# A change to a kernel

A Trainium2 kernel in raw Bass. Each change is traced through the code before it is run; then its result is given, and at the end why.

## The inputs

From the reference program:

~~~python
D_MODEL = 1024
BATCH = 1
SEQ = 512
DEPTH = 2
CHUNK = 64
N_MEM = 256
RMS_EPS = 1e-6
S5_WIDTH = D_MODEL // 2
S5_GROUP = 16
S5_GROUPS = S5_WIDTH // S5_GROUP
S5_STATE = 64
S5_DT_MIN = 0.001
S5_DT_MAX = 0.1
GDN_HEAD_DIM = 128
GDN_WIDTH = D_MODEL // 2
GDN_HEADS = GDN_WIDTH // GDN_HEAD_DIM
GDN_CONV = 4
GDN_DT_MIN = 0.001
GDN_DT_MAX = 0.1
AB_IN = S5_WIDTH + 4 * GDN_WIDTH + 2 * GDN_HEADS
CA_HEADS = 16
CA_HEAD_DIM = D_MODEL // CA_HEADS
CA_LEFT_CHUNKS = 8
CA_BAND = (CA_LEFT_CHUNKS + 1) * CHUNK
MAX_REL_DIST = 128
XA_HEADS = 4
XA_HEAD_DIM = D_MODEL // XA_HEADS
FFN_HIDDEN = -(-8 * D_MODEL // (3 * 256)) * 256
N_EVEN = (DEPTH + 1) // 2
N_ODD = DEPTH // 2
kernel_name = "hybrid_s5_deltanet_chunkattn_encoder"
F32 = jnp.float32
~~~

The reference program's inputs, by name, type and shape:

~~~text
x: float32 [1, 512, 1024]
mem: float32 [1, 256, 1024]
ab_norm_g: float32 [1, 1024]
ab_w_in: float32 [1, 1024, 2568]
ab_w_out: float32 [1, 1024, 1024]
s5_a_re: float32 [1, 32, 64]
s5_a_im: float32 [1, 32, 64]
s5_log_dt: float32 [1, 32]
s5_b_re: float32 [1, 32, 64, 16]
s5_b_im: float32 [1, 32, 64, 16]
s5_c_re: float32 [1, 32, 16, 64]
s5_c_im: float32 [1, 32, 16, 64]
s5_d: float32 [1, 32, 16]
s5_w_glu: float32 [1, 512, 512]
s5_b_glu: float32 [1, 512]
gdn_conv_w: float32 [1, 4, 1536]
gdn_a_log: float32 [1, 4]
gdn_dt_bias: float32 [1, 4]
gdn_out_norm_g: float32 [1, 128]
c_norm_g: float32 [1, 1024]
c_w_qkv: float32 [1, 1024, 3072]
c_w_out: float32 [1, 1024, 1024]
c_q_norm_g: float32 [1, 64]
c_k_norm_g: float32 [1, 64]
c_rel_bias: float32 [1, 16, 257]
mem_norm_g: float32 [1024]
xa_norm_g: float32 [2, 1024]
xa_w_q: float32 [2, 1024, 1024]
xa_w_kv: float32 [2, 1024, 2048]
xa_w_out: float32 [2, 1024, 1024]
xa_q_norm_g: float32 [2, 256]
xa_k_norm_g: float32 [2, 256]
f_norm_g: float32 [2, 1024]
f_w_gate: float32 [2, 1024, 2816]
f_w_up: float32 [2, 1024, 2816]
f_w_down: float32 [2, 2816, 1024]
~~~

## The kernel

This version passes the check below. Parts that the changes do not touch are left out, as marked.

~~~python
# ... lines 1 to 4 stand in the diff
F32R = mybir.dt.float32r
ALU = mybir.AluOpType
ACT = mybir.ActivationFunctionType
AX = mybir.AxisListType.X
P = 128
D = 1024
SEQ = 512
N_MEM = 256
DEPTH = 2
KT = D // P
TT = SEQ // P
MT = N_MEM // P
CHUNK = 64
# ... lines 18 to 26 left out
GH = 4
GD = 128
# ... lines 29 to 36 left out
BAND_W = SEQ
LEVELS = 5
BAND_E = BAND_W + P - 1
# ... lines 40 to 50 left out
CON = {n: i * P for i, n in enumerate(["ident", "same", "first", "second"])}
CON.update({n: 4 * P + i * CHUNK for i, n in enumerate(["inc", "neg", "m1", "m2", "m3", "m4", "m5", "m6", "one"])})
N_CON = 4 * P + 9 * CHUNK
TOP = 53120
LINE = 64
# ... lines 56 to 61 stand in the diff
        def tensor_at(name, at, dtype, *shape):
            assert at % 8 == 0
            with nc.sbuf_tensor(f"below_{name}", [P, at], F32), nc.sbuf_tensor(name, [P, *shape], dtype) as v:
                return v[(slice(None),) * (1 + len(shape))]
        def rounded(name, at, *shape):
            return tensor_at(name, at, F32R, *shape)
# ... lines 68 to 71 left out
        sb = tensor_at("sb", SB0, F32, TOP - SB0)
        ps = ctx.enter_context(nc.psum_tensor("ps", [P, 8, 512], F32))
# ... lines 74 to 81 left out
        SERIES = {"norm": ("n0", "m", "x0", "f0", "c", "x1", "f1"), "back": ("mo", "kv0", "xq0", "xo0", "d0", "ca", "co", "kv1", "xq1", "xo1", "d1")}
        GOES_ON = {**{f"bias_in{i}": (f"x_tile{i}", 16) for i in range(TT)},
                   "glu_landed": ("wab_in", 16), "g_v": ("u_s", 8),
                   "cat_hi": ("go_sq", TT), "cat_lo": ("go_n", TT), "mem_kept": ("cat_s5", 1),
# ... lines 86 to 92 stand in the diff
                if tail == "mm":
                    return {"kv": 4 * (MT - 1), "ca": 6 * (TT - 1), "d": 2 * TT - 1}.get(tag.rstrip("01"), 2 * (TT - 1))
                return 2 * TT if tail == "x" and tag.rstrip("01") in ("mo", "xo", "d", "co") else None
            n = MT if tag == "m" else TT
            return {"sq": 2 * n, "sum": 1, "root": 1, "rinv": 1, "hv": n,
                    "turned": KT, "outa": KT, "outv": KT}.get(tail)
        def named(name):
            if name in GOES_ON:
                return GOES_ON[name]
            head, _, tail = name.partition("_")
# ... lines 103 to 110 left out
        def sem(name):
            name = named(name)[0]
            if name not in sems:
                sems[name] = ctx.enter_context(nc.semaphore(name))
            return sems[name]
        def reg(at, *shape):
            n = 1
            for s in shape:
                n *= s
            v = sb[:, at - SB0:at - SB0 + n]
            if len(shape) == 2:
                v = v.rearrange("p (a b) -> p a b", a=shape[0])
            if len(shape) == 3:
                v = v.rearrange("p (a b c) -> p a b c", a=shape[0], b=shape[1])
            if len(shape) == 4:
                v = v.rearrange("p (a b c d) -> p a b c d", a=shape[0], b=shape[1], c=shape[2])
            return v
# ... lines 128 to 140 left out
        ss2 = fixed(2, TT)
# ... lines 142 to 145 left out
        rms_m = fixed(3, MT)
# ... lines 147 to 150 left out
        base = fixed.at
        assert base % LINE == 0
        def pcol(name, i=0):
            return par[:, PAR[name][0] + i:PAR[name][0] + i + 1]
        def pcols(name):
            return par[:, PAR[name][0]:PAR[name][0] + PAR[name][1]]
        def ccol(name):
            return con[:, CON[name]:CON[name] + (CHUNK if CON[name] >= 4 * P else P)]
        CHUNKS = (slice(0, CHUNK), slice(CHUNK, P))
        ident = ccol("ident")
# ... lines 161 to 214 left out
        arena = base + (KT + 3 * GH + GH + KT) * SEQ
# ... lines 216 to 234 left out
        split = {"a": 0, "v": 0}
# ... lines 236 to 255 left out
        def of(pair, *at):
            if len(pair) == 4:
                pair, at = pair[2 * (at[0] // 4):2 * (at[0] // 4) + 2], (at[0] % 4, *at[1:])
            return tuple(v[(slice(None), *at)] for v in pair)
        def bc(ap, axis, n):
            v = ap.unsqueeze(axis)
            shape = list(v.shape)
            shape[axis] = n
            return v.broadcast_to(shape)
        count = {}
        def after(name, n):
            return n + named(name)[1]
        def link(eng, ins, name):
            ins.then_inc(sem(name), 1)
            name = named(name)[0]
            count[name] = count.get(name, 0) + 1
            eng.wait_ge(sem(name), count[name])
# ... lines 273 to 291 left out
            a.activation(nrm[:, 1, 0:n], nrm[:, 0, 0:n], ACT.Sqrt, bias=pcol("eps"), scale=1.0 / D).then_inc(sem(f"{t}_root"), 1)
# ... lines 293 to 311 left out
            link(v, v.tensor_scalar(eps_row, nrm[:, 0, :], EPS / D, EPS * EPS, ALU.mult, ALU.add), "dve_step")
# ... lines 313 to 332 left out
            a.activation(warm, pcol("one"), ACT.Sqrt).then_inc(sem("act_warm"), 1)
# ... lines 334 to 336 left out
        def squares_act(a, t, x, junk, dst, ready=None, halves=(0, 1)):
            for half in halves:
                if half == 1:
                    sqrt_table(a)
                for i in range(x.shape[1]):
                    if t == "n0":
                        a.wait_ge(sem(f"x_tile{i}"), 16)
                    if ready is not None:
                        a.wait_ge(sem(ready), after(ready, half * x.shape[1] + i + 1))
                    n = half * x.shape[1] + i
                    if n >= 2:
                        a.wait_ge(sem(f"{t}_sq"), after(f"{t}_sq", n - 1))
                    a.activation(junk[:, (n % 2) * 512:(n % 2 + 1) * 512], x[:, i, half * 512:(half + 1) * 512], ACT.Square,
                                      accum_out=dst[:, half, i:i + 1]).then_inc(sem(f"{t}_sq"), 1)
            if halves[-1] == 1:
                a.wait_ge(sem(f"{t}_sq"), after(f"{t}_sq", 2 * x.shape[1]))
        def ready_T(pe, t, k):
            pe.wait_ge(sem(f"{t}_outv"), after(f"{t}_outv", k + 1))
        def rows_pe(pe, t, name, srcT, tiles, bank, ready=None, bank_free=None, between=None, mid=None):
# ... lines 356 to 389 left out
        catT = mix(KT, SEQ)
        qkvT = mix(3 * GH, SEQ)
# ... lines 392 to 397 left out
        x0 = reg(base, TT, D)
# ... lines 399 to 423 left out
        hg = reg(arena + 7680 + 4096, 4, SEQ)
# ... lines 425 to 446 left out
                    pe.wait_ge(sem("conv"), n - 7)
# ... lines 448 to 464 left out
            link(v, v.tensor_scalar(y, b, pcol("conv", 3 * 12 + n), None, ALU.mult), "dve_step")
            for s in (1, 2, 3):
                ins = v.scalar_tensor_tensor(y[:, s:SEQ], b[:, 0:SEQ - s], pcol("conv", (3 - s) * 12 + n),
                                             y[:, s:SEQ], ALU.mult, ALU.add)
# ... lines 469 to 471 left out
                    ins.then_inc(sem("conv"), 1)
        def silu_act(a, n):
            a.wait_ge(sem("conv"), n + 1)
# ... lines 475 to 491 left out
            pe.wait_ge(sem("logit_rows"), after("logit_rows", 1))
            for i in range(TT):
                ins = pe.transpose(ps[:, 7, i * 4 * GH:(i + 1) * 4 * GH], logit_rows[:, i * P:(i + 1) * P], ident[0:4 * GH, 0:4 * GH])
            ins.then_inc(sem("logit_turned"), 1)
# ... lines 496 to 505 left out
            a.wait_ge(sem("s5_arg"), 1)
# ... lines 507 to 511 left out
        def s5_params_pool(g):
            ch = "s5_pool"
            a_re, a_im = pcols("a_re"), pcols("a_im")
            g.wait_ge(sem("s5_dt"), 1)
# ... lines 516 to 519 left out
            src = sm["th"]
            for c in PI_PARTS:
                link(g, g.tensor_scalar(sm["t"], sm["n"], c, None, ALU.mult), ch)
                link(g, g.tensor_tensor(sm["r"], src, sm["t"], ALU.subtract), ch)
                src = sm["r"]
            link(g, g.tensor_scalar(sm["r"], sm["r"], 3.1415925, -3.1415925, ALU.min, ALU.max), "s5_arg")
            g.wait_ge(sem("s5_fn"), 4)
# ... lines 527 to 538 left out
            g.wait_ge(sem("s5_rd"), 1)
# ... lines 540 to 556 left out
            one = (sm["cs"][:, S5_G:S5_COLS], sm["sn"][:, S5_G:S5_COLS])
# ... lines 558 to 588 left out
            link(v, v.tensor_tensor(V_re, cr, vr, ALU.mult), "dve_step")
            link(v, v.tensor_tensor(t1, ci, vi, ALU.mult), "dve_step")
# ... lines 591 to 599 left out
            v.wait_ge(sem("s5_den"), 1)
            v.reciprocal(sm["rd"], sm["den"]).then_inc(sem("s5_rd"), 1)
        def s5_g_dve(v, n):
# ... lines 603 to 606 left out
            gs = slice(8 * n, 8 * n + 8)
# ... lines 608 to 612 left out
            link(v, v.tensor_tensor(t, hi, bc(B2[:, gs, :], 2, 8), ALU.mult), "dve_step")
# ... lines 614 to 617 left out
        def s5_tables_pe(pe):
            pe.wait_ge(sem("s5_g"), 5)
            for s in range(10):
# ... lines 621 to 624 left out
                bank = ps[:, 4 + s % 3, :]
# ... lines 626 to 671 left out
        def s5_states_pe(pe):
            pe.wait_ge(sem("s5_copied"), 10)
            pe.wait_ge(sem("gcum"), 1)
            pe.wait_ge(sem("decays"), 3)
# ... lines 676 to 730 left out
        def s5_y_evac(eng, b):
            dst = yS[0:S5_C].rearrange("p i (g two c) -> p i g two c", two=2, c=S5_CH)[:, :, 4 * (b % 4):4 * (b % 4) + 4, b // 4, :]
            return dst, ps[0:S5_C, b, :].rearrange("p (g i c) -> p i g c", g=4, i=8)
        def s5_out_act(a):
            for b in range(4):
                a.wait_ge(sem("s5_y"), b + 1)
                a.activation(*s5_y_evac(a, b), ACT.Copy).then_inc(sem("y_a"), 1)
# ... lines 738 to 741 left out
        def s5_back_pe(pe):
            for f in range(4):
                pe.wait_ge(sem("y_a"), after("y_a", f + 1))
                pe.wait_ge(sem("y_v"), after("y_v", f + 1))
                for i in range(8):
                    ins = pe.transpose(ps[:, f, (7 - i) * S5_C:(8 - i) * S5_C], yS[0:S5_C, i, f * P:(f + 1) * P], ident[0:S5_C, 0:S5_C])
                ins.then_inc(sem("s5_yt"), 1)
        def s5_glu_dve(v):
# ... lines 750 to 761 stand in the diff
                a.activation(hg[:, f, :], yP[:, f, :], ACT.Gelu_apprx_tanh).then_inc(sem("gelu_s"), 1)
        def s5_gated_act(a):
            for f in range(4):
# ... lines 765 to 768 left out
                a.activation(sg[:, f, :], ps[:, 4 + f, :], ACT.Sigmoid, bias=pcol("b_glu", f)).then_inc(sem("glu_s"), 1)
        def s5_glu_pe(pe):
            w = full(take(pe, "glu"), 4)
            for f in range(4):
                for k in range(4):
                    if f == 0:
                        pe.wait_ge(sem("gelu_s"), k + 1)
                    ins = pe.matmul(ps[:, 4 + f, :], w[:, k, f * P:(f + 1) * P], hg[:, k, :], start=(k == 0), stop=(k == 3))
                if f < 3:
                    ins.then_inc(sem("glu_mm"), 1)
# ... lines 779 to 799 stand in the diff
        def small(*shape):
            n = 1
            for c in shape:
                n *= c
            v = memT.rearrange("p k n -> p (k n)")[:, small_at[0]:small_at[0] + n]
            small_at[0] += n
            return v.rearrange("p (a b) -> p a b", a=shape[0]) if len(shape) == 2 else v
        gs = {n: small(TT, GH) for n in "z az e1 l1 sp g eb beta gc tail gamma ss_o r_o".split()}
# ... lines 808 to 813 stand in the diff
        logit_rows = reg(base + 1024, SEQ)[0:4 * GH]
        def logits_rows_dve(v):
            v.wait_ge(sem("logit_mm"), 1)
            v.tensor_copy(logit_rows, ps[0:4 * GH, 7, :]).then_inc(sem("logit_rows"), 1)
        def logits_dve(v):
            v.wait_ge(sem("logit_turned"), after("logit_turned", 1))
            b = ps[:, 7, 0:TT * 16].rearrange("p (i a n) -> p i a n", i=TT, a=2)
            link(v, v.tensor_copy(logits, b[:, :, 0, :]), "dve_step")
            v.tensor_tensor(logits, logits, b[:, :, 1, :], ALU.add).then_inc(sem("logit"), 1)
        def gates_dve(v):
            ch = "dve_step"
            link(v, v.tensor_copy(lg, logits), ch)
            link(v, v.tensor_tensor(gs["z"], lg[:, :, 0:GH], bc(pcols("dt_bias"), 1, TT), ALU.add), ch)
            link(v, v.tensor_scalar(gs["az"], gs["z"], -1.0, None, ALU.mult), ch)
            link(v, v.tensor_tensor(gs["az"], gs["az"], gs["z"], ALU.max), "gate_in")
            v.wait_ge(sem("gate_fn"), 3)
            link(v, v.scalar_tensor_tensor(gs["sp"], gs["z"], 0.0, gs["l1"], ALU.max, ALU.add), ch)
            link(v, v.tensor_tensor(gs["sp"], gs["sp"], bc(ea, 1, TT), ALU.mult), ch)
            link(v, v.tensor_scalar(gs["g"], gs["sp"], -1.0, None, ALU.mult), "g_ready")
            link(v, v.tensor_scalar(gs["eb"], gs["eb"], 1.0, None, ALU.add), ch)
            link(v, v.reciprocal(gs["beta"], gs["eb"]), ch)
# ... lines 835 to 837 left out
            link(v, v.tensor_copy(gs["gc"].rearrange("p a b -> p (a b)"), ps[:, 7, 0:16]), ch)
            link(v, v.tensor_tensor(gs["tail"].rearrange("p a b -> p (a b)"), ps[:, 7, 16:32],
                                    gs["gc"].rearrange("p a b -> p (a b)"), ALU.subtract), "gcum")
        def gates_act(a):
            a.wait_ge(sem("gate_in"), 1)
            link(a, a.activation(gs["e1"], gs["az"], ACT.Exp, scale=-1.0), "act_step")
            a.activation(gs["l1"], gs["e1"], ACT.Ln, bias=pcol("one")).then_inc(sem("gate_fn"), 1)
            a.activation(gs["eb"], lg[:, :, GH:2 * GH], ACT.Exp, scale=-1.0).then_inc(sem("gate_fn"), 1)
            a.activation(ea, pcols("a_log"), ACT.Exp).then_inc(sem("gate_fn"), 1)
        def gates_decays_act(a):
            a.wait_ge(sem("gcum"), 1)
            a.activation(gs["gamma"], gs["gc"], ACT.Exp).then_inc(sem("decays"), 1)
            a.activation(gs["tail"], gs["tail"], ACT.Exp).then_inc(sem("decays"), 1)
            a.activation(dec.rearrange("p a b -> p (a b)"), ps[:, 7, 32:64], ACT.Exp).then_inc(sem("decays"), 1)
        def gates_pe(pe):
            pe.wait_ge(sem("g_ready"), 1)
            g = gs["g"].rearrange("p a b -> p (a b)")
            for r in CHUNKS:
                pe.matmul(ps[r, 7, 0:16], ccol("inc")[r], g[r], start=True, stop=True)
# ... lines 857 to 958 stand in the diff
            for l in range(LEVELS):
                for i in range(TT):
                    if l == 0:
                        g.wait_ge(sem("g_u"), TT)
                    else:
# ... lines 964 to 970 stand in the diff
                    pe.wait_ge(sem("sv_t0"), i - 1)
                for h in range(GH):
                    for r in CHUNKS:
                        ins = pe.matmul(ps[r, i % 2, h * CHUNK:(h + 1) * CHUNK], U_m[r, i, h, :], ccol("one")[r], start=True, stop=True)
# ... lines 975 to 1006 left out
        def solve_act(a):
            for i in range(TT):
                a.wait_ge(sem("sv_tr"), i + 1)
                a.activation(flat3(T_m[:, i]), ps[:, i % 2, 0:SOLVE_W], ACT.Copy).then_inc(sem("sv_t0"), 1)
            for n in range(LEVELS * TT):
# ... lines 1012 to 1014 left out
                a.activation(flat3(Y_m[:, n % TT]), ps[:, n % 2, 0:SOLVE_W], ACT.Copy).then_inc(sem("sv_yc"), 1)
        def solve_dve(v):
            for n in range(LEVELS * TT):
# ... lines 1018 to 1021 left out
                v.tensor_tensor(flat3(U_m[:, i]), flat3(U_m[:, i]), ps[:, 2 + n % 3, 0:SOLVE_W], ALU.subtract).then_inc(sem("sv_u"), 1)
                if n < (LEVELS - 1) * TT:
                    v.tensor_tensor(flat3(T_m[:, i]), flat3(T_m[:, i]), ps[:, 5 + n % 3, 0:SOLVE_W], ALU.subtract).then_inc(sem("sv_t"), 1)
# ... lines 1025 to 1040 left out
        def uw_act(a):
            for i in range(TT):
                a.wait_ge(sem("uw"), 2 * i + 1)
                for n, r in enumerate(CHUNKS):
                    a.activation(flat3(u_n[r, i]), ps[r, 4 * (i % 2) + n, :], ACT.Copy).then_inc(sem("u_c"), 1)
        def uw_dve(v):
            v.memset(state, 0.0).then_inc(sem("s_new"), 1)
            for i in range(TT):
                v.wait_ge(sem("uw"), 2 * i + 2)
                v.tensor_copy(wk_T[:, i].rearrange("p h (c t) -> p c h t", c=2),
                              ps[:, 4 * (i % 2) + 2:4 * (i % 2) + 4, 0:SOLVE_W].rearrange("p c (h t) -> p c h t", h=GH)).then_inc(sem("wk_c"), 1)
# ... lines 1052 to 1074 left out
        def rec_dve(v):
            for c in range(NCH):
# ... lines 1077 to 1082 left out
                v.tensor_tensor(w_c[r, c % 2, :], flat3(u_n[r, i]), ps[r, c % 2, :], ALU.subtract).then_inc(sem("r_w"), 1)
                v.wait_ge(sem("r_kw"), c + 1)
                v.wait_ge(sem("s_new"), 1 + GH * c)
                for h in range(GH):
                    v.scalar_tensor_tensor(state[:, h, :], state[:, h, :], dec[:, c % 2, i * GH + h:i * GH + h + 1],
                                                ps[:, 4 + c % 2, h * P:(h + 1) * P], ALU.mult, ALU.add).then_inc(sem("s_new"), 1)
                if c % 2 == 1 and c >= 3:
                    gout_sums(v, (c - 3) // 2)
        def rec_act(a):
            for c in range(NCH):
                i, r = c // 2, slice(64 * (c % 2), 64 * (c % 2) + 64)
                a.wait_ge(sem("r_om"), c + 1)
                a.activation(flat3(o_t[r, i]), ps[r, 2 + c % 2, :], ACT.Copy).then_inc(sem("r_o"), 1)
                if c % 2 == 1:
                    a.wait_ge(sem("r_o"), c + 1)
                    a.activation(o_sq[:, i], o_t[:, i], ACT.Square).then_inc(sem("go_sq"), 1)
        def gout_act(a):
            sqrt_table(a)
            a.wait_ge(sem("go_ss"), 4)
            a.activation(gs["r_o"], gs["ss_o"], ACT.Sqrt, bias=pcol("eps"), scale=1.0 / GD).then_inc(sem("go_rt"), 1)
        def gout_sums(v, i):
            v.wait_ge(sem("go_sq"), i + 1)
            v.tensor_reduce(gs["ss_o"][:, i, :], o_sq[:, i], AX, ALU.add).then_inc(sem("go_ss"), 1)
        def gout_dve(v):
# ... lines 1107 to 1109 left out
            for i in range(TT):
                v.tensor_tensor(o_t[:, i], o_t[:, i], bc(gs["r_o"][:, i, :], 2, GD), ALU.mult).then_inc(sem("go_n"), 1)
            for h in range(GH):
                v.wait_ge(sem("go_tr"), h + 1)
                v.scalar_tensor_tensor(cat_f[:, h, :], ps[:, 4 + h, :], pcol("gdn_g"), gateT[:, h, :], ALU.mult, ALU.mult).then_inc(sem("gdn_done"), 1)
# ... lines 1115 to 1121 stand in the diff
            for h in range(GH):
                a.wait_ge(sem("gdn_done"), h + 1)
                a.activation(cat[2][:, h, :], cat_f[:, h, :], ACT.Copy).then_inc(sem("cat_hi"), 1)
        def gout_lo(v, h):
            v.wait_ge(sem("cat_hi"), after("cat_hi", h + 1))
            v.tensor_tensor(cat[3][:, h, :], cat_f[:, h, :], cat[2][:, h, :].bitcast(F32), ALU.subtract).then_inc(sem("cat_lo"), 1)
        def abo_pool(g):
            g.wait_ge(sem("uw"), 2 * TT)
# ... lines 1130 to 1135 stand in the diff
            pe.wait_ge(sem("s_new"), 1 + GH * NCH)
            pe.wait_ge(sem("go_n"), TT)
            for h in range(GH):
                for i in range(TT):
# ... lines 1140 to 1147 stand in the diff
        hT = (rounded("h_hi", low.at, KT, SEQ), rounded("h_lo", low.at + 4096, KT, SEQ))
        high_a = high(4096)
        high_b = high(4096)
# ... lines 1151 to 1153 left out
        at_b, at_c, at_d, at_e, at_f = (arena + 4096 * n for n in range(1, 6))
# ... lines 1155 to 1159 left out
        mem_T = (rounded("mem_hi", at_b, KT, N_MEM), rounded("mem_lo", at_b + 2048, KT, N_MEM))
        mem_T1 = (rounded("mem1_hi", at_e, KT, N_MEM), rounded("mem1_lo", at_e + 2048, KT, N_MEM))
        oT = (rounded("o_hi", arena, KT, SEQ), rounded("o_lo", at_c, KT, SEQ))
# ... lines 1163 to 1168 stand in the diff
        pT_x = [reg(at_e + 2048 + 1024 * n, MT, SEQ) for n in range(2)]
        mem_x = rows(high_a, MT)
        xs = Space(at_f + 2048 + 1200, at_f + 4096)
# ... lines 1172 to 1176 left out
        def mem_keep_pool(g):
            g.wait_ge(sem("m_outv"), after("m_outv", KT))
            g.tensor_tensor(memT, mem_T[0].bitcast(F32), mem_T[1].bitcast(F32), ALU.add).then_inc(sem("mem_kept"), 1)
        def mem_split_act(a):
            a.wait_ge(sem("mem_kept"), after("mem_kept", 1))
            a.wait_ge(sem("c_o"), CH // 2)
            a.activation(mem_T1[0], memT, ACT.Copy).then_inc(sem("mem_hi"), 1)
        def mem_split_dve(v):
            v.wait_ge(sem("mem_hi"), 1)
            v.tensor_tensor(mem_T1[1], memT, mem_T1[0].bitcast(F32), ALU.subtract).then_inc(sem("mem_lo"), 1)
        def mem_sp(sp):
            sp.wait_ge(sem("uw"), 2 * TT)
            sp.dma_start(mem_x, A["mem"].rearrange("(i p) n -> p i n", p=P)).then_inc(sem("mem_in"), 16)
# ... lines 1190 to 1195 left out
        def kv_act(a, l):
# ... lines 1197 to 1209 left out
            a.activation(kr, kss, ACT.Sqrt, bias=pcol("eps"), scale=1.0 / XD).then_inc(sem(f"{t}_rt"), 1)
            pieces_hi(a, f"kv{l}3_1")
            for i in range(MT):
                kv_wait(a, l, 2, i)
                a.activation(xv[:, i, 0:512], ps[:, 4 + i, :], ACT.Copy).then_inc(sem(f"{t}_v"), 1)
            pieces_hi(a, f"kv{l}3_1", 1)
            for i in range(MT):
                kv_wait(a, l, 3, i)
                a.activation(xv[:, i, 512:1024], ps[:, 6 + i, :], ACT.Copy).then_inc(sem(f"{t}_v"), 1)
        def kv_turned_act(a, l):
            t = f"kv{l}"
            for k in range(4):
                a.wait_ge(sem(f"{t}_turned"), after(f"{t}_turned", k // 2 * 2 + 2))
                a.activation(xk_T[:, k, :], ps[:, k // 2, k % 2 * N_MEM:(k % 2 + 1) * N_MEM], ACT.Copy,
                             scale=pcol(f"xk_g{l}", k % 2)).then_inc(sem(f"{t}_kTa"), 1)
        def kv_dve(v, l):
# ... lines 1226 to 1229 left out
            for j in range(2):
                for i in range(MT):
                    v.tensor_tensor(xk_rows[:, i, j * 512:(j + 1) * 512].rearrange("p (h n) -> p h n", h=2),
                                         ps[:, 2 * j + i, :].rearrange("p (h n) -> p h n", h=2),
                                         bc(kr[:, i, 2 * j:2 * j + 2], 2, XD), ALU.mult).then_inc(sem(f"{t}_k"), 1)
# ... lines 1235 to 1264 left out
        def xq_act(a, l):
            t = f"xq{l}"
            a.wait_ge(sem("eps_rows"), after("eps_rows", 3 * l + 1))
            for j in range(2):
                pieces_hi(a, f"xq{l}1_1", j)
                sqrt_table(a)
                for i in range(TT):
# ... lines 1272 to 1279 left out
                    a.activation(qr[:, i, 2 * j:2 * j + 2], qss[:, i, 2 * j:2 * j + 2], ACT.Sqrt,
                                 bias=eps_q[:, i:i + 1]).then_inc(sem(f"{t}_rt"), 1)
# ... lines 1282 to 1334 left out
        def xa_act(a, l):
            t = f"xa{l}"
            def exps(h):
# ... lines 1338 to 1340 left out
                for i in range(TT):
                    a.activation(p_x[h % 2][:, i, :], ps[:, 2 * (h % 2) + i // 2, (i % 2) * 256:(i % 2) * 256 + 256], ACT.Exp,
                                      bias=nmax[:, h % 2, i:i + 1], accum_out=psum_x[:, h % 2, i:i + 1]).then_inc(sem(f"{t}_exp"), 1)
# ... lines 1344 to 1461 left out
        def ffn_up_pool(g, l):
            g.memset(spare[:, 1:2], 0.0).then_inc(sem(f"f{l}_alo"), 2)
            with g.Fori(0, FT // 2) as j:
                for s in range(2):
                    at = bass.ds(j * (2 * SEQ) + s * SEQ, SEQ)
# ... lines 1467 to 1516 left out
        CA_TRI = P * TT * (TT + 1) // 2
        def p_c(m, e, i):
            at = base + (2 * (m % 2) + e) * CA_TRI + P * (i * (i + 1) // 2)
            return reg(at, (i + 1) * P)
        def pT_c(e, s):
            at = base + (4 + e) * CA_TRI + P * (s * TT - s * (s - 1) // 2)
            return reg(at, (TT - s) * P)
        def ca_score(i, e):
            bank, c0 = {3: (0, 0), 2: (2, 0), 0: (2, 3 * P), 1: (0, 0)}[i]
# ... lines 1526 to 1554 left out
        def ca_proj_dve(v):
            link(v, v.tensor_scalar(cq_scaled, pcol("cq_g"), CD ** -0.5, None, ALU.mult), "c_scale")
            for n in range(16):
# ... lines 1558 to 1563 left out
                dst = (q_rows if n < 8 else ck_rows)[:, n % 4, (n // 4 % 2) * 512:(n // 4 % 2 + 1) * 512]
# ... lines 1565 to 1577 left out
        def ca_turn_evac(eng, act):
            for m in range(0 if act else 1, 16, 2):
                eng.wait_ge(sem("ca_turned"), m + 1)
                dst, src = (cqT if m < 8 else ckT)[:, m % 8, :], ps[:, m % 8, :]
                if m < 8:
                    dst, src = dst.rearrange("p (i n) -> p i n", i=TT), src.rearrange("p (i n) -> p i n", i=TT)[:, :, ::-1]
# ... lines 1584 to 1626 left out
        def ca_copy(eng, m, n):
# ... lines 1628 to 1632 left out
            dst, src = pT_c(e, s), ps[:, 4 + g % 3, s * P:SEQ]
# ... lines 1634 to 1645 left out
        def ca_sp(sp, h):
# ... lines 1647 to 1651 left out
            src = bass.AP(e.tensor, h * BAND_E, [[1, P], [1, BAND_W]])
# ... lines 1653 to 1674 left out
        def ca_dve(v):
# ... lines 1676 to 1687 left out
            def out_lo(m):
                v.wait_ge(sem("c_oc"), m + 1)
                v.tensor_tensor(c_oT[1][:, m, :].rearrange("p (i n) -> p i n", i=TT),
                                ps[:, 7, :].rearrange("p (i n) -> p i n", i=TT)[:, :, ::-1],
                                c_oT[0][:, m, :].bitcast(F32).rearrange("p (i n) -> p i n", i=TT), ALU.subtract).then_inc(sem("c_ol"), 1)
            def rescale(m, e):
                v.wait_ge(sem("c_exp"), 8 * m + 4 * e + 4)
                v.reciprocal(c_rec[:, m % 2, e], c_sum[:, m % 2, e]).then_inc(sem("c_rec"), 1)
# ... lines 1696 to 1724 left out
        def load_panel(sp, name):
# ... lines 1726 to 1732 left out
            for dst, src in panels[n][1]:
                if name in whole_slot:
                    sp.dma_start(dst(slots[whole_slot[name]]), src).then_inc(sem(f"{name}_landed"), 16)
                else:
                    sp.dma_start(dst(raw[n % 2]), src).then_inc(slot_landed[n % 2], 16)
# ... lines 1738 to 1744 left out
        def _(sp):
            for i in range(TT):
                sp.dma_start(x0[:, i, :], A["x"][i * P:(i + 1) * P, :]).then_inc(sem(f"x_tile{i}"), 16)
# ... lines 1748 to 1772 left out
        def _(pe):
            pe.wait_ge(sem("con_in"), 16)
            norm_pe(pe, "n0", x0, h0)
            for p in range(4):
# ... lines 1777 to 1782 stand in the diff
            s5_tm_pe(pe)
# ... lines 1784 to 1797 stand in the diff
            def cat_ready(k):
                if k == 0:
                    pe.wait_ge(sem("r_o"), NCH)
# ... lines 1801 to 1805 left out
            pe.wait_ge(sem("mo_x"), after("mo_x", 8))
# ... lines 1807 to 1829 left out
        def _(a):
# ... lines 1831 to 1834 left out
            a.activation(w_ab_split[:, :, 0, :], w_ab, ACT.Copy).then_inc(sem("wab_hi"), 1)
# ... lines 1836 to 1839 left out
            for n in range(12, 16):
                pieces_hi(a, *ab_ahead(n))
# ... lines 1842 to 1862 stand in the diff
            rec_act(a)
# ... lines 1864 to 1874 stand in the diff
                        pieces_hi(a, "cao1_1", half)
                        squares_act(a, "x1", x, sq_junk, ss2, "co_x", (half,))
# ... lines 1877 to 1908 left out
        def _(v):
# ... lines 1910 to 1914 left out
            v.tensor_tensor(w_ab_split[:, :, 1, :], w_ab, w_ab_split[:, :, 0, :].bitcast(F32), ALU.subtract).then_inc(sem("wab_lo"), 1)
# ... lines 1916 to 1920 left out
                    s5_rd_dve(v)
                if n >= 8:
                    s5_g_dve(v, n - 8)
# ... lines 1924 to 1942 stand in the diff
            gout_dve(v)
            split["v"] = where["abo1_0"]
            norm_rows_dve(v, "m", mem_x, mem_x, rms_m)
# ... lines 1946 to 1948 left out
            for l in range(DEPTH):
# ... lines 1950 to 1975 left out
                if l == 0:
# ... lines 1977 to 1981 left out
                    outproj_dve(v, "co", cao, x)
        @block.gpsimd
        def _(g):
# ... lines 1985 to 1990 stand in the diff
            mem_keep_pool(g)
            ffn_up_pool(g, 0)
            ca_pool(g)
# ... lines 1994 to 2020 left out
    for name, (at, n) in PAR.items():
# ... lines 2022 to 2055 left out
~~~

## The check

Each version is built for the chip and then run in the instruction-level simulator with its race detector on. The run must end, and the outputs must be finite and agree with the reference within bounds. A version can fail by a data race, a semaphore race, a deadlock, NaN or inf, wrong values, a read of memory that it has not written, or a refusal by the build. The simulator fills memory that was never written with NaN and refuses most reads of bytes that still belong to an earlier tile.

## Change 1, to the kernel above

~~~diff
--- before.py
+++ after.py
@@ -1,4 +1,5 @@
 from contextlib import ExitStack
+import math
 import concourse.bass as bass
 from concourse import mybir
 F32 = mybir.dt.float32
@@ -56,6 +57,7 @@
 TWO_PI = 6.283185307179586
 PI_PARTS = (6.28125, 0.0019353071693331003, 1.0253114e-11)
 ROUND = 12582912.0
+LN_QSCALE = -0.5 * math.log(GD)
 def build_program(nc, A):
     ctx = ExitStack()
     with ctx:
@@ -86,7 +88,7 @@
                    "f_gate": ("sv_y", LEVELS * TT), "f_rmm": ("r_kw", NCH), "f_rbc": ("r_om", NCH), "eps_rows": ("sv_d", LEVELS * TT),
                    "c_pv2": ("sv_u", LEVELS * TT),
                    "c_mask": ("sv_mask", LEVELS * TT), "c_rec": ("sv_yc", LEVELS * TT),
-                   "logit_rows": ("s5_dt", 1), "logit_turned": ("s5_rd", 1),
+                   "s5_gate": ("s5_fn", 4), "g_roots": ("s5_den", 1), "g_coef": ("s5_arg", 1), "logit_rows": ("s5_dt", 1), "logit_turned": ("s5_rd", 1),
                    "s5_pad": ("conv", 12), "y_v": ("conv", 20), "y_a": ("u_s", 4)}
         def in_series(what, tail, tag):
             if what == "back":
@@ -750,12 +752,12 @@
             for f in range(4):
                 v.wait_ge(sem("s5_yt"), f + 1)
                 v.scalar_tensor_tensor(yP[:, f, :], uP[:, f, :], pcol("s5_d", f), ps[:, f, :], ALU.mult, ALU.add).then_inc(sem("y_d"), 1)
-        def s5_gated_dve(v):
+        def s5_gated_pool(g):
             for f in range(4):
-                v.wait_ge(sem("glu_s"), f + 1)
-                v.tensor_tensor(catT[:, f, :].rearrange("p (c l) -> p l c", l=8),
+                g.wait_ge(sem("glu_s"), f + 1)
+                g.tensor_tensor(catT[:, f, :].rearrange("p (c l) -> p l c", l=8),
                                      sg[:, f, :].rearrange("p (l c) -> p l c", l=8),
-                                     hg[:, f, :].rearrange("p (l c) -> p l c", l=8), ALU.mult)
+                                     hg[:, f, :].rearrange("p (l c) -> p l c", l=8), ALU.mult).then_inc(sem("s5_gate"), 1)
         def s5_glu_act(a):
             for f in range(4):
                 a.wait_ge(sem("y_d"), f + 1)
@@ -779,21 +781,17 @@
                 else:
                     ins.then_inc(panel_used, 1)
         gd = Space(hT_at, top)
-        q_n, k_n, k_b, q_g = gd(GH, GD), gd(GH, GD), gd(GH, GD), gd(GH, GD)
-        q_nT, k_nT, k_bT = gd(GH, P), gd(GH, P), gd(GH, P)
-        dec_m = gd(GH, CHUNK)
-        ssq = gd(2, GH)
-        rq = gd(2, GH)
-        co = {n: gd(GH) for n in "q qg k kb kbg kt".split()}
+        q_g = gd(GH, GD)
+        dec_m = gd(2, 2, GH, CHUNK)
         gd = Space(arena, top)
         k_bg, v_b, k_t = gd(TT, GH, GD), gd(TT, GH, GD), gd(TT, GH, GD)
         q_gT = gd(TT, GH, P)
-        A_T, Y_m, QK_T = gd(TT, GH, CHUNK), gd(TT, GH, CHUNK), gd(TT, GH, CHUNK)
-        U_m, T_m, A_l = gd(TT, GH, CHUNK), gd(TT, GH, CHUNK), gd(TT, GH, CHUNK)
+        AQ_T = gd(TT, 2, GH, CHUNK)
+        U_m, Y_m, T_m, A_l = gd(TT, GH, CHUNK), gd(TT, GH, CHUNK), gd(TT, GH, CHUNK), gd(TT, GH, CHUNK)
+        A_T, QK_T = AQ_T[:, :, 0], AQ_T[:, :, 1]
         o_sq = reg(arena + 18432, TT, GH, GD)
-        k_sq = o_sq[:, 0:2]
         gd.at = arena + 20480
-        g_bc = gd(GH, P)
+        g_bc = gd(2, 3 * GH, CHUNK)
         state = gd(GH, GD)
         w_c = gd(2, GH * GD)
         small_at = [0]
@@ -808,6 +806,11 @@
         ea = small(GH)
         dec = small(2, TT * GH)
         lg = small(TT, 2 * GH)
+        ssq, rq, lnss = small(TT, 2 * GH), small(TT, 2 * GH), small(TT, 2 * GH)
+        ln_eb = small(TT, GH)
+        co = {n: small(TT, GH) for n in "qg kb kbg kt gck".split()}
+        g_rows = small(TT, 3 * GH)
+        sq_T = reg(base, 2, SEQ)
         qkv0 = base + KT * SEQ
         u_n, wk_T, o_t = reg(qkv0, TT, GH, GD), reg(qkv0 + 2048, TT, GH, P), reg(qkv0 + 4096, TT, GH, GD)
         flat3 = lambda a: a.rearrange("p a b -> p (a b)")
@@ -857,102 +860,118 @@
             for n, m in enumerate(("same", "first", "second")):
                 ins = pe.matmul(ps[:, 7, 16 * (n + 1):16 * (n + 2)], ccol(m), g, start=True, stop=True)
             ins.then_inc(sem("gcum_mm"), 1)
+        def gdn_squares_act(a):
+            a.wait_ge(sem("conv"), 12)
+            for n in range(2 * GH):
+                if n >= 2:
+                    a.wait_ge(sem("g_ss"), n - 1)
+                a.activation(sq_T[:, n % 2, :], qkvT[:, n, :], ACT.Square).then_inc(sem("g_sq"), 1)
+        def gdn_squares_pe(pe):
+            for n in range(2 * GH):
+                pe.wait_ge(sem("g_sq"), n + 1)
+                for i in range(TT):
+                    ins = pe.matmul(ps[:, 3, i * 2 * GH + n:i * 2 * GH + n + 1], sq_T[:, n % 2, i * P:(i + 1) * P], pcol("one"), start=True, stop=True)
+                ins.then_inc(sem("g_ss"), 1)
+        def gdn_squares_dve(v):
+            v.wait_ge(sem("g_ss"), 2 * GH)
+            v.tensor_copy(flat3(ssq), ps[:, 3, 0:TT * 2 * GH]).then_inc(sem("g_roots"), 1)
+        def gdn_roots_act(a):
+            a.wait_ge(sem("g_roots"), after("g_roots", 1))
+            a.activation(lnss, ssq, ACT.Ln, bias=pcol("eps")).then_inc(sem("g_rt"), 1)
+            a.activation(ln_eb, gs["eb"], ACT.Ln).then_inc(sem("g_rt"), 1)
+            a.activation(rq, ssq, ACT.Sqrt, bias=pcol("eps")).then_inc(sem("g_rt"), 1)
+        def gdn_coef_dve(v):
+            ch = "dve_step"
+            v.wait_ge(sem("g_rt"), 3)
+            v.wait_ge(sem("decays"), 3)
+            link(v, v.reciprocal(flat3(rq), flat3(rq)), ch)
+            r_q, r_k, ln_q, ln_k = rq[:, :, 0:GH], rq[:, :, GH:], lnss[:, :, 0:GH], lnss[:, :, GH:]
+            v.scalar_tensor_tensor(co["qg"], r_q, GD ** -0.5, gs["gamma"], ALU.mult, ALU.mult).then_inc(sem("g_coef"), 1)
+            link(v, v.tensor_tensor(co["kb"], r_k, gs["beta"], ALU.mult), ch)
+            v.tensor_tensor(co["kbg"], co["kb"], gs["gamma"], ALU.mult).then_inc(sem("g_coef"), 1)
+            v.tensor_tensor(co["kt"], r_k, gs["tail"], ALU.mult).then_inc(sem("g_coef"), 1)
+            v.scalar_tensor_tensor(co["gck"], ln_k, 0.5, gs["gc"], ALU.mult, ALU.add).then_inc(sem("g_coef"), 1)
+            v.tensor_copy(g_rows[:, :, 0:GH], gs["g"]).then_inc(sem("g_coef"), 1)
+            v.scalar_tensor_tensor(g_rows[:, :, GH:2 * GH], ln_k, -0.5, ln_eb, ALU.mult, ALU.subtract).then_inc(sem("g_coef"), 1)
+            v.tensor_scalar(g_rows[:, :, 2 * GH:], ln_q, -0.5, LN_QSCALE, ALU.mult, ALU.add).then_inc(sem("g_coef"), 1)
+            v.wait_ge(sem("g_coef"), after("g_coef", 7))
         def gdn_turn_pe(pe, i):
             if i == 0:
                 pe.wait_ge(sem("qkv_s"), 12)
                 pe.wait_ge(sem("y_d"), 4)
             else:
-                pe.wait_ge(sem("g_tok"), 6 * i)
+                pe.wait_ge(sem("g_tok"), 3 * i)
                 pe.wait_ge(sem("g_v"), after("g_v", 4 * i))
             for n in range(3):
                 for h in range(GH):
                     ins = pe.transpose(ps[:, n, h * P:(h + 1) * P], qkvT[:, n * GH + h, i * P:(i + 1) * P], ident)
                 ins.then_inc(sem("g_tr"), 1)
-        def gdn_back_pe(pe, i):
-            pe.wait_ge(sem("g_tok"), 6 * i + 4)
-            if i == 0:
-                pe.wait_ge(sem("glu_s"), 4)
-            else:
-                pe.wait_ge(sem("g_at"), 2 * i)
-            for n, src in enumerate((q_n, k_n, k_b, q_g)):
-                for h in range(GH):
-                    ins = pe.transpose(ps[:, 3 + n, h * P:(h + 1) * P], src[:, h, :], ident)
-                ins.then_inc(sem("g_back"), 1)
         def gdn_prod_pe(pe, i):
-            pe.wait_ge(sem("g_ft"), 4 * i + 4)
-            if i == 0:
-                pe.wait_ge(sem("decays"), 3)
-            for bank, left, right in ((7, k_nT, k_bT), (3, k_nT, q_nT)):
+            if i >= 2:
+                pe.wait_ge(sem("g_at"), i - 1)
+            for n, right in enumerate((GH, 0)):
                 for h in range(GH):
                     for r in CHUNKS:
-                        ins = pe.matmul(ps[r, bank, h * CHUNK:(h + 1) * CHUNK], left[:, h, r], right[:, h, r], start=True, stop=True)
-                ins.then_inc(sem("g_prod"), 1)
+                        t = slice(i * P + r.start, i * P + r.stop)
+                        at = (n * GH + h) * CHUNK
+                        ins = pe.matmul(ps[r, 3 + 3 * (i % 2), at:at + CHUNK], qkvT[:, GH + h, t], qkvT[:, right + h, t], start=True, stop=True)
+            ins.then_inc(sem("g_prod"), 1)
+        def gdn_row_pe(pe, i):
             pe.wait_ge(sem("g_bc"), i + 1)
+            if i >= 2:
+                pe.wait_ge(sem("g_diff"), i - 1)
+            for n in range(2):
+                for h in range(GH):
+                    at = (n * GH + h) * CHUNK
+                    for left, right in ((h, "inc"), ((n + 1) * GH + h, "one")):
+                        for r in CHUNKS:
+                            pe.matmul(ps[r, 4 + 3 * (i % 2), at:at + CHUNK], g_bc[r, i % 2, left, :], ccol(right)[r],
+                                      start=right == "inc", stop=False)
+                    for r in CHUNKS:
+                        ins = pe.matmul(ps[r, 4 + 3 * (i % 2), at:at + CHUNK], ccol("one")[r], ccol("neg")[r], start=False, stop=True)
+            ins.then_inc(sem("g_row"), 1)
+        def gdn_back_pe(pe, i):
+            pe.wait_ge(sem("g_tok"), 3 * i + 1)
+            if i > 0:
+                pe.wait_ge(sem("g_ft"), i)
             for h in range(GH):
-                for r in CHUNKS:
-                    ins = pe.matmul(ps[r, 4, h * CHUNK:(h + 1) * CHUNK], g_bc[r, h, r], ccol("inc")[r], start=True, stop=True)
-            ins.then_inc(sem("g_row"), 1)
+                ins = pe.transpose(ps[:, 5, h * P:(h + 1) * P], q_g[:, h, :], ident)
+            ins.then_inc(sem("g_back"), 1)
+        def gdn_bc_act(a, i):
+            if i == 0:
+                a.wait_ge(sem("g_coef"), after("g_coef", 7))
+            if i >= 2:
+                a.wait_ge(sem("g_row"), i - 1)
+            a.activation(g_bc[:, i % 2], bc(g_rows[:, i, :], 2, CHUNK), ACT.Copy).then_inc(sem("g_bc"), 1)
         def gdn_tok_act(a, i):
-            for n in range(2):
-                a.wait_ge(sem("g_tr"), 3 * i + n + 1)
-                if i > 0:
-                    a.wait_ge(sem("g_ss"), 2 * i - 1 + n)
-                a.activation(flat3(k_sq[:, n]), ps[:, n, :], ACT.Square).then_inc(sem("g_sq"), 1)
-            a.wait_ge(sem("g_ss"), 2 * i + 2)
-            a.activation(rq, ssq, ACT.Sqrt, bias=pcol("eps")).then_inc(sem("g_rt"), 1)
             a.wait_ge(sem("g_tr"), 3 * i + 3)
             for h in range(GH):
                 a.activation(v_b[:, i, h, :], ps[:, 2, h * P:(h + 1) * P], ACT.Copy, scale=gs["beta"][:, i, h:h + 1]).then_inc(sem("g_v"), 1)
-            if i > 0:
-                a.wait_ge(sem("g_row"), i)
-            a.activation(g_bc, bc(gs["g"][:, i, :], 2, P), ACT.Copy).then_inc(sem("g_bc"), 1)
         def gdn_back_act(a, i):
-            if i > 0:
-                a.wait_ge(sem("g_row"), i)
-            for n, dst in enumerate((q_nT, k_nT, k_bT, q_gT[:, i, :, :])):
-                a.wait_ge(sem("g_back"), 4 * i + n + 1)
-                a.activation(dst, ps[:, 3 + n, :].rearrange("p (a b) -> p a b", a=GH), ACT.Copy).then_inc(sem("g_ft"), 1)
+            a.wait_ge(sem("g_back"), i + 1)
+            a.activation(flat3(q_gT[:, i]), ps[:, 5, :], ACT.Copy).then_inc(sem("g_ft"), 1)
         def gdn_dec_act(a, i):
-            a.wait_ge(sem("g_diff"), 4 * i + 4)
-            a.activation(dec_m, dec_m, ACT.Exp).then_inc(sem("g_dec"), 1)
+            a.wait_ge(sem("g_diff"), i + 1)
+            a.activation(dec_m[:, i % 2], dec_m[:, i % 2], ACT.Exp).then_inc(sem("g_dec"), 1)
         def gdn_tok_dve(v, i):
-            for n in range(2):
-                v.wait_ge(sem("g_sq"), 2 * i + n + 1)
-                link(v, v.tensor_reduce(ssq[:, n, :], k_sq[:, n], AX, ALU.add), "g_ss")
-            if i == 0:
-                v.wait_ge(sem("decays"), 3)
-            v.wait_ge(sem("g_rt"), i + 1)
-            ch = "dve_step"
-            link(v, v.reciprocal(rq, rq), ch)
-            link(v, v.tensor_scalar(co["q"], rq[:, 0, :], GD ** -0.5, None, ALU.mult), ch)
-            link(v, v.tensor_tensor(co["qg"], co["q"], gs["gamma"][:, i, :], ALU.mult), ch)
-            link(v, v.tensor_tensor(co["kb"], rq[:, 1, :], gs["beta"][:, i, :], ALU.mult), ch)
-            link(v, v.tensor_tensor(co["kbg"], co["kb"], gs["gamma"][:, i, :], ALU.mult), ch)
-            link(v, v.tensor_tensor(co["kt"], rq[:, 1, :], gs["tail"][:, i, :], ALU.mult), ch)
-            if i > 0:
-                v.wait_ge(sem("g_back"), 4 * i)
-                v.wait_ge(sem("g_row"), i)
             v.wait_ge(sem("g_tr"), 3 * i + 2)
             if i > 0:
-                gdn_diff_dve(v, i - 1)
-            for dst, bank, c in ((q_n, 0, co["q"]), (k_n, 1, rq[:, 1, :]), (k_b, 1, co["kb"]), (q_g, 0, co["qg"]),
-                                 (k_bg[:, i], 1, co["kbg"]), (k_t[:, i], 1, co["kt"])):
-                v.tensor_tensor(dst, ps[:, bank, :].rearrange("p (a b) -> p a b", a=GH), bc(c, 2, GD), ALU.mult).then_inc(sem("g_tok"), 1)
+                v.wait_ge(sem("g_back"), i)
+            for dst, bank, c in ((q_g, 0, "qg"), (k_bg[:, i], 1, "kbg"), (k_t[:, i], 1, "kt")):
+                v.tensor_tensor(dst, ps[:, bank, :].rearrange("p (a b) -> p a b", a=GH), bc(co[c][:, i, :], 2, GD), ALU.mult).then_inc(sem("g_tok"), 1)
         def gdn_diff_dve(v, i):
             v.wait_ge(sem("g_row"), i + 1)
-            for h in range(GH):
-                v.scalar_tensor_tensor(dec_m[:, h, :], ps[:, 4, h * CHUNK:(h + 1) * CHUNK], gs["gc"][:, i, h:h + 1],
-                                            ccol("neg"), ALU.subtract, ALU.add).then_inc(sem("g_diff"), 1)
-        def gdn_prod_dve(v, i):
-            if i == TT - 1:
-                gdn_diff_dve(v, i)
+            v.tensor_tensor(dec_m[:, i % 2], ps[:, 4 + 3 * (i % 2), :].rearrange("p (n a b) -> p n a b", n=2, a=GH),
+                            bc(bc(co["gck"][:, i, :], 1, 2), 3, CHUNK), ALU.subtract).then_inc(sem("g_diff"), 1)
+        def gdn_mask_dve(v, i):
             v.wait_ge(sem("g_dec"), i + 1)
-            for dst, bank in ((A_T, 7), (QK_T, 3)):
-                v.tensor_tensor(dst[:, i], ps[:, bank, 0:SOLVE_W].rearrange("p (a b) -> p a b", a=GH), dec_m, ALU.mult).then_inc(sem("g_at"), 1)
+            v.wait_ge(sem("g_prod"), i + 1)
+            v.tensor_tensor(AQ_T[:, i], ps[:, 3 + 3 * (i % 2), :].rearrange("p (n a b) -> p n a b", n=2, a=GH), dec_m[:, i % 2],
+                            ALU.mult).then_inc(sem("g_at"), 1)
         SOLVE_W = GH * CHUNK
         def solve_start_pool(g):
             for i in range(TT):
-                g.wait_ge(sem("g_at"), 2 * i + 1)
+                g.wait_ge(sem("g_at"), i + 1)
                 link(g, g.tensor_tensor(U_m[:, i], A_T[:, i], bc(ccol("m1"), 1, GH), ALU.mult), "s5_pool")
                 g.tensor_tensor(U_m[:, i], bc(ccol("one"), 1, GH), U_m[:, i], ALU.subtract).then_inc(sem("g_u"), 1)
         def solve_masks_pool(g):
@@ -964,7 +983,7 @@
                         g.wait_ge(sem("sv_y"), (l - 1) * TT + i + 1)
                     g.tensor_tensor(A_l[:, i], A_T[:, i], bc(ccol(f"m{l + 2}"), 1, GH), ALU.mult).then_inc(sem("sv_mask"), 1)
         def solve_pe(pe):
-            pe.wait_ge(sem("g_at"), 2 * TT)
+            pe.wait_ge(sem("g_at"), TT)
             for i in range(TT):
                 pe.wait_ge(sem("g_u"), TT)
                 if i >= 2:
@@ -1115,7 +1134,7 @@
                 if h > 0:
                     gout_lo(v, h - 1)
             gout_lo(v, GH - 1)
-        cat = (rounded("s5_hi", arena + 8192, 4, SEQ), rounded("s5_lo", arena + 2048, 4, SEQ),
+        cat = (rounded("s5_hi", arena + 10240, 4, SEQ), rounded("s5_lo", arena + 2048, 4, SEQ),
                rounded("gdn_hi", arena + 16384, 4, SEQ), rounded("gdn_lo", base + 2048, 4, SEQ))
         cat_f = reg(arena + 18432, GH, SEQ)
         def gout_hi_act(a):
@@ -1130,6 +1149,7 @@
             for name in ("abo0_0", "abo0_1"):
                 piece_lo(g, where[name])
             s5_half = catT[:, 0:4, :]
+            g.wait_ge(sem("s5_gate"), after("s5_gate", 4))
             link(g, g.tensor_copy(cat[0], s5_half), "s5_pool")
             g.tensor_tensor(cat[1], s5_half, cat[0].bitcast(F32), ALU.subtract).then_inc(sem("cat_s5"), 1)
         def gout_pe(pe):
@@ -1140,8 +1160,8 @@
                     ins = pe.transpose(ps[:, 4 + h, i * P:(i + 1) * P], o_t[:, i, h, :], ident)
                 ins.then_inc(sem("go_tr"), 1)
         def xres_sp(sp):
-            sp.wait_ge(sem("g_at"), 2 * TT)
-            sp.wait_ge(sem("g_row"), TT)
+            sp.wait_ge(sem("g_at"), TT)
+            sp.wait_ge(sem("g_back"), TT)
             sp.dma_start(x, A["x"].rearrange("(i p) n -> p i n", p=P)).then_inc(sem("x_in"), 16)
         low = Space(base, hT_at)
         high = Space(arena, top)
@@ -1163,6 +1183,7 @@
         xo_junk = reg(at_b, 1024)
         xk_rows = rows(reg(at_c, 2048), MT)
         sq_junk = reg(at_c + 2048, 1024)
+        m_junk = reg(at_c, 1024)
         xk_T = reg(at_d, KT, N_MEM)
         xv = reg(at_d + 2048, MT, D)
         p_x = [reg(at_e + 1024 * n, TT, N_MEM) for n in range(2)]
@@ -1777,6 +1798,7 @@
                 ab_groups_pe(pe, p)
             ab_groups_pe(pe, 4)
             logits_pe(pe)
+            gdn_squares_pe(pe)
             s5_tables_pe(pe)
             gates_pe(pe)
             s5_states_pe(pe)
@@ -1784,14 +1806,15 @@
             s5_out_pe(pe)
             s5_back_pe(pe)
             gdn_turn_pe(pe, 0)
+            gdn_prod_pe(pe, 0)
             s5_glu_pe(pe)
-            gdn_back_pe(pe, 0)
+            pe.wait_ge(sem("glu_s"), 4)
             for i in range(TT):
+                gdn_row_pe(pe, i)
+                gdn_back_pe(pe, i)
                 if i + 1 < TT:
                     gdn_turn_pe(pe, i + 1)
-                gdn_prod_pe(pe, i)
-                if i + 1 < TT:
-                    gdn_back_pe(pe, i + 1)
+                    gdn_prod_pe(pe, i + 1)
             solve_pe(pe)
             uw_pe(pe)
             rec_pe(pe)
@@ -1842,21 +1865,25 @@
                 gate_act(a, n)
             for n in range(16, 20):
                 u_act(a, n)
+            gdn_squares_act(a)
             gates_act(a)
             s5_tables_act(a)
             gates_decays_act(a)
+            gdn_roots_act(a)
             s5_tm_act(a)
             s5_out_act(a)
             s5_glu_act(a)
+            gdn_bc_act(a, 0)
             gdn_tok_act(a, 0)
             s5_gated_act(a)
-            gdn_back_act(a, 0)
+            gdn_bc_act(a, 1)
             for i in range(TT):
+                gdn_back_act(a, i)
+                gdn_dec_act(a, i)
                 if i + 1 < TT:
                     gdn_tok_act(a, i + 1)
-                gdn_dec_act(a, i)
-                if i + 1 < TT:
-                    gdn_back_act(a, i + 1)
+                if i + 2 < TT:
+                    gdn_bc_act(a, i + 2)
             solve_act(a)
             uw_act(a)
             pieces_hi(a, "abo0_1")
@@ -1864,11 +1891,11 @@
             gout_act(a)
             gout_hi_act(a)
             a.wait_ge(sem("mem_in"), 16)
-            squares_act(a, "m", mem_x, sq_junk, rms_m)
+            squares_act(a, "m", mem_x, m_junk, rms_m)
             norm_root_act(a, "m", MT)
             pieces_hi(a, "abo1_1", 1)
             norm_out_act(a, "m", MT, mem_T, "mem_g", ("kv00_1",))
-            squares_act(a, "x0", x, sq_junk, ss2, "mo_x")
+            squares_act(a, "x0", x, m_junk, ss2, "mo_x")
             for l in range(DEPTH):
                 if l == 1:
                     for half in range(2):
@@ -1924,19 +1951,21 @@
             pieces_lo(v, *ab_ahead(15))
             logits_rows_dve(v)
             logits_dve(v)
+            gates_dve(v)
             s5_pad_dve(v)
-            gates_dve(v)
+            gdn_squares_dve(v)
             gates_sums_dve(v)
             s5_v_dve(v)
             s5_states_dve(v)
+            gdn_coef_dve(v)
             s5_out_dve(v)
             s5_glu_dve(v)
             gdn_tok_dve(v, 0)
-            s5_gated_dve(v)
             for i in range(TT):
+                gdn_diff_dve(v, i)
                 if i + 1 < TT:
                     gdn_tok_dve(v, i + 1)
-                gdn_prod_dve(v, i)
+                gdn_mask_dve(v, i)
             solve_dve(v)
             uw_dve(v)
             rec_dve(v)
@@ -1985,6 +2014,7 @@
             g.wait_ge(sem("par_in"), 16)
             s5_params_pool(g)
             g.wait_ge(sem("con_in"), 16)
+            s5_gated_pool(g)
             solve_start_pool(g)
             solve_masks_pool(g)
             abo_pool(g)
~~~

### Trace

1. Hunks, in order.
- `import math`, `LN_QSCALE = -0.5 * math.log(GD)`.
- Three aliases: `s5_gate` on `s5_fn` from 4, `g_roots` on `s5_den` from 1, `g_coef` on `s5_arg` from 1.
- The S5 gate product moves from VectorE to GpSimd, with an increment.
- Layout: `q_g` and a two-slot `dec_m` at `hT_at`; `AQ_T` merges `A_T` and `QK_T`; `g_bc` is [2, 12, 64]; new `small` tiles; `sq_T` at `base`.
- Norms come from a ones-matmul into bank 3. Products use raw q and k, and norms and beta enter the exponent. Banks are 3/6 (products), 4/7 (rows), 5 (back).
- Counts on `g_at`, `g_tok`, `g_ft`, `g_back` and `g_diff` shrink. `cat[0]` moves to `arena + 10240`; `m_junk` is new; `xres_sp` waits on `g_back`.
- Queue orders change, with `gates_dve` now before `s5_pad_dve`.

2. Aliases. `g_coef` gets seven increments in `gdn_coef_dve` (qg, kbg, kt, gck and three `g_rows` blocks); kb goes through `link`. So `after("g_coef", 7)` = 8 on a semaphore left at 1. `g_roots` goes 1 to 2 on the queue that had already waited for `s5_den` ≥ 1. `s5_gate` goes 4 to 8 on Pool, after Pool's own wait for `s5_fn` 4.
Can `s5_pad` (on `conv` past 12) meet ACT's `conv` ≥ 12? It now follows `gates_dve`, which waits for `gate_fn` from `gates_act`, issued after `gdn_squares_act`. So that wait is passed before any pad increment.

3. `gdn_squares_act` reads `qkvT` with a wait on `conv`, not `qkv_s`. ScalarE would be reading its own SiLU output without a direct wait on it. ACT then runs `pieces_hi(a, *ab_ahead(n))` for n = 12 to 15, and `u_act` for 16 to 19 follows PE groups, which would consume those pieces. That chain, ACT to PE to ACT, would order the SiLUs first, but `silu_act`, `u_act` and the piece waits are left out. This stays a risk without a shown failure.

4. Squares slots: trips 0 and 1 use slots 0 and 1; trip 2 waits for `g_ss` ≥ 1; trip 7 waits for ≥ 6, trip 5's reader of slot 1. PE writes column `i*8+n` of bank 3, 32 columns, each a lone `start=True, stop=True`, so cleared bits lose nothing. DVE copies it after `g_ss` 8. The next bank 3 users come after `s5_states_pe`'s wait for `gcum`, which DVE raises after that copy. `sq_T` spans `base` to +1024 and `logit_rows` starts at +1024: disjoint.

5. Start-up cycle? ACT squares need PE squares, which follow `logits_pe`, whose product DVE copies into `logit_rows` before `gates_dve`. `gates_dve` needs `gates_act` after the squares. `gdn_roots_act` needs `g_roots`, issued by DVE before `gates_sums_dve`. `gdn_coef_dve` needs `g_rt` 3, issued before `s5_tm_act`. No cycle appears in the printed lines.

6. Algebra. The row matmul with constant columns of `g_bc` against "inc" gives gc of the column token. Against "one" (the 64-wide identity, as `U_m = one - ...` uses it) it gives `g_rows` at the column token, and identity against "neg" adds the mask. DVE subtracts gc + 0.5 ln k of the row token. Exponent for n = 0: gc_t − gc_s − 0.5 ln k_t − ln eb_t − 0.5 ln k_s, which is beta and both k norms, since beta = 1/eb and `eb` already has its 1 added. For n = 1: −0.5 ln q_t + ln(128^-0.5). Both equal the old normalised products. Blocks in `prod` match, with `(GH, 0)` putting k first.

7. Accumulation flags: inc `start=True`, one `False`, neg `stop=True`, each head finished before the next head's start clears bank bits. The two chunks lie in different quadrants, so their starts do not clear each other.

8. Loop run. PE: turn0, prod0 (bank 3, freed by `y_d` 4), glu, `glu_s` 4, row0 (bank 4, `g_bc` 1), back0 (`g_tok` 1), turn1 (`g_tok` 3, `g_v` 4), prod1 (bank 6). Row1 uses bank 7, freed by `glu_s`. Trip 2: prod2 waits `g_at` 1 (mask0), row2 waits `g_diff` 1 and `g_bc` 3; ACT's bc2 waits `g_row` 1. Last: prod3 waits `g_at` 2, back3 waits `g_tok` 10 and `g_ft` 3. DVE: diff0, tok1 (`g_tr` 5, `g_back` 1), mask0. ACT: back0, dec0, tok1, bc2. Every wait is fed by something issued earlier in the needed order; no cycle.

9. Solve start: `g_at` 4 implies mask3, hence `g_dec` 4, hence ACT's tok3 and back3 issued before it, so banks 2 and 5 are drained under in-order ScalarE. DVE drained the other banks earlier.

10. Space: `AQ_T` is 8192 to 10240, U 10240, Y 11264, T 12288, A_l 13312 to 14336. `g_bc` 1536, `state` 512 and `w_c` 1024 end at +23552, under the +24576 that `xs` reaches. `small` adds 96+16+80+48 words against memT's 2048. `cat[0]` lands on U and Y, dead once `uw` 8 is reached, and leaves `QK_T` alone for the recurrence. `m_junk` at 8192 is written after `gout_hi_act`, so `QK_T` has been read; `xk_rows` shares it, but its values need `kv_act`'s root, after `squares_act` waited out its last square.

11. Pool gate: does a write overtake its reads? `hg` is 11776 to 13824; Y, T and A_l there are written only after Pool's `g_u`, behind the gate in Pool's queue. The early writer is mask0 into `AQ_T`, and it does not wait for `s5_gate`. If `sg` lay in 8192 to 10240 this would race; the line placing `sg` is left out. `catT` reaches `abo_pool` behind `after("s5_gate", 4)`. Both operands and output are SBUF, legal for GpSimd.

12. `xres_sp`: `g_back` 4 covers `q_g`, and `g_at` 4 covers `dec_m`.

13. Weighing. No printed line yields a certain fault. The riskiest new access is Pool's read of `sg` and `hg`; the wait on `g_u` closes `hg`, while `sg` rests on an unseen address. The `qkvT` read in step 3 is second. Both would be data races. The expectation is a pass.

Verdict before the run: it passes the check (chance of passing: 75 in 100).

### Result

The version failed with a data race.

~~~text
RaceCondition: Single-core race (core 0)
READ(sb) without proper synchronization with prior op WRITE(sb) which is DVE instruction #90, but this READ is only synchronized with DVE instructions through #89.
Prior Instruction I-9235 : DVE TensorTensor wait:S[dve_step]>=41 out=[dt.float32@sb_set+49480:[[50792, 128], [1, 32]]] in=[dt.float32@sb_set+49480:[[50792, 128], [1, 32]], dt.float32@ps_set+3592:[[4096, 128], [16, 4], [1, 8]]] op=AluOpType.add  update:S[logit]++1
Current Instruction I-9236 : DVE TensorCopy out=[dt.float32@memT_set+244:[[2048, 128], [1, 32]]] in=[dt.float32@sb_set+49480:[[50792, 128], [1, 32]]]  update:S[dve_step]++1
~~~

## Trying a fix

The message names two VectorE instructions. I-9235, DVE #90, is the add that ends `logits_dve`: it writes `logits` in `sb` and raises `logit`. I-9236 is the first `tensor_copy` of `gates_dve`, into `lg`. It carries no wait and is synchronised only through #89, so its read may meet the write in flight; queue order does not cover it. The change set this off by placing `gates_dve` before `s5_pad_dve`, which used to stand between the two and likely waited there. The repair has to make VectorE wait for the add. `link` on `logit` does so at the producer and keeps its single increment. The same slip may sit in `gdn_squares_act`: ScalarE reads `qkvT`, likely its own SiLU output, behind `conv` alone. It gets the wait for `qkv_s` 12 that `gdn_turn_pe` uses.

~~~diff
--- before.py
+++ after.py
@@ -823,5 +823,5 @@
             b = ps[:, 7, 0:TT * 16].rearrange("p (i a n) -> p i a n", i=TT, a=2)
             link(v, v.tensor_copy(logits, b[:, :, 0, :]), "dve_step")
-            v.tensor_tensor(logits, logits, b[:, :, 1, :], ALU.add).then_inc(sem("logit"), 1)
+            link(v, v.tensor_tensor(logits, logits, b[:, :, 1, :], ALU.add), "logit")
         def gates_dve(v):
             ch = "dve_step"
@@ -862,4 +862,5 @@
             ins.then_inc(sem("gcum_mm"), 1)
         def gdn_squares_act(a):
+            a.wait_ge(sem("qkv_s"), 12)
             a.wait_ge(sem("conv"), 12)
             for n in range(2 * GH):
~~~

`link` still raises `logit` once and then holds VectorE at 1, so the copy into `lg` follows the landed add. The wait for `qkv_s` 12 could block only if some of those increments came after the squares, and the printed ScalarE order leaves no place for that. What weighs more is a fault hidden behind this one: GpSimd reads `sg`, whose address is left out, while VectorE goes on to write `AQ_T`. A pass is likelier than not. Chance of passing: 73 in 100.

The patched version passed the check.

The run confirms the `link` on `logit`, which cures the fault; the patched version was not run on a chip. That `s5_pad_dve` waited there, and that `qkvT` is ScalarE's SiLU output, are guesses at left-out lines. That no `qkv_s` increment comes after the squares also rests on left-out lines; only the pass bears it out. The `qkv_s` hunk had no run alone, so its need is unproven; it counts twelve where the squares read eight blocks. A `wait_ge` on `logit` opening `gates_dve` should serve too.

## Why change 1 failed

The rule is on the Trainium skill's VectorE page: program order does not make a same-engine read-after-write safe; there a copy of the tail of a tile just written saw the last ≈32 bf16 columns stale on trn2. The read here directly follows its writer and is only 32 columns wide, so a chip could read stale values too.

The trace in hindsight. Step 1 noted "`gates_dve` now before `s5_pad_dve`", but no step examined the new neighbours. Step 2 used the move only for the `conv` count, and step 5 walked the same queue looking only for a cycle. Neither asks what orders the data between `logits_dve` and `gates_dve`, which the printed lines answer: nothing does. Step 13's "No printed line yields a certain fault" is therefore false.

Step 11 is also incomplete: besides mask0, later writes of `v_b`, `k_bg`, `k_t` and `q_gT` do not wait for `s5_gate`. The address of `sg` is not printed, so the printed lines do not settle that question; the checker raised no race in the patched version, which keeps the gate on Pool. Step 3's `qkvT` question is met there by a wait, but no run showed a fault.

To carry over. When a change reorders calls on one VectorE or ScalarE queue, check each write of the calls before that no wait yet covers against the reads of the calls after. A bare `then_inc` on the writer does not order a later read on the same queue; the check wants an explicit drain, or a wait before the read that covers that increment or one of a later compute instruction on the writer's queue.
